# A change to a kernel

A Trainium2 kernel in raw Bass. Each change is traced through the code before it is run; then its result is given, and at the end why.

## The inputs

From the reference program:

~~~python
D_MODEL = 1024
BATCH = 1
SEQ = 512
DEPTH = 1
DEC_BATCH = 8
DEC_SEQ = 4
PAST_LEN = 2048
PAGE_SIZE = 128
ATT_HEADS = 8
ATT_KV_HEADS = 2
ATT_HEAD_DIM = 64
ATT_GROUP = ATT_HEADS // ATT_KV_HEADS
WINDOW = 128
ROPE_THETA = 10000.0
DN_HEADS = 4
DN_HEAD_DIM = 128
CONV_WIDTH = 4
DN_CHUNK = 64
MEM_LEN = 256
X_HEADS = 4
X_HEAD_DIM = D_MODEL // X_HEADS
N_KEYS = 128
N_EXPERTS = N_KEYS * N_KEYS
PEER_HEADS = 8
PEER_QDIM = 256
PEER_TOPK = 16
PEER_BLOCK = 128
LN_EPS = 1e-5
RMS_EPS = 1e-6
NEG_INF = -1e30
DEEPNORM_ALPHA = (2 * DEPTH) ** 0.25
DEEPNORM_BETA = (8 * DEPTH) ** -0.25
ATT_Q = ATT_HEADS * ATT_HEAD_DIM
ATT_KV = ATT_KV_HEADS * ATT_HEAD_DIM
DN_W = DN_HEADS * DN_HEAD_DIM
MIX_WIDTH = ATT_Q + DN_W
CONV_CH = 3 * DN_W
IN_SIZES = (ATT_Q, ATT_KV, ATT_KV, CONV_CH, DN_HEADS, DN_HEADS, DN_W)
IN_SPLITS = tuple(int(s) for s in np.cumsum(IN_SIZES)[:-1])
kernel_name = 'hymba_swa_gdn_peer_step'
~~~

The reference program's inputs, by name, type and shape:

~~~text
x_prompt: float32 [1, 512, 1024]
x_sample: float32 [8, 4, 1024]
cache_swa_k: float32 [1, 8, 128, 2, 64]
cache_swa_v: float32 [1, 8, 128, 2, 64]
state_dn: float32 [1, 8, 4, 128, 128]
state_dn_conv: float32 [1, 8, 3, 1536]
cache_mem_k: float32 [1, 8, 256, 4, 256]
cache_mem_v: float32 [1, 8, 256, 4, 256]
mem_prompt: float32 [1, 256, 1024]
w_in: float32 [1, 1024, 2824]
w_conv: float32 [1, 4, 1536]
dn_a_log: float32 [1, 4]
dn_dt_bias: float32 [1, 4]
dn_norm_g: float32 [1, 128]
attn_sinks: float32 [1, 8]
w_o: float32 [1, 1024, 1024]
ln1_g: float32 [1, 1024]
ln1_b: float32 [1, 1024]
w_cq: float32 [1, 1024, 1024]
w_ck: float32 [1, 1024, 1024]
w_cv: float32 [1, 1024, 1024]
w_co: float32 [1, 1024, 1024]
ln2_g: float32 [1, 1024]
ln2_b: float32 [1, 1024]
w_pq: float32 [1, 1024, 8, 256]
peer_keys1: float32 [1, 128, 128]
peer_keys2: float32 [1, 128, 128]
peer_u: float32 [1, 16384, 1024]
peer_v: float32 [1, 16384, 1024]
ln3_g: float32 [1, 1024]
ln3_b: float32 [1, 1024]
~~~

## The kernel

This version passes the check below. Parts that the changes do not touch are left out, as marked.

~~~python
from contextlib import ExitStack
import concourse.bass as bass
from concourse import mybir
F32 = mybir.dt.float32
F32R = mybir.dt.float32r
U32 = mybir.dt.uint32
ALU = mybir.AluOpType
ACT = mybir.ActivationFunctionType
AX = mybir.AxisListType.X
P = 128
D = 1024
KD = D // P
SEQ = 512
NB, NL = 8, 4
SAMP = NB * NL
TOK = SEQ + SAMP
HALF = TOK // 2
NT = 5
ROWS = [P, P, P, P, SAMP]
# ... lines 20 to 22 left out
MEM = 256
XH = 4
NK = 128
PH, TOPK = 8, 16
# ... lines 27 to 38 left out
K_ID = _cols(P)
K_SWA = _cols(2 * P)
K_SMP = _cols(P + SAMP)
K_UT = _cols(P)
K_ONE = _cols(P)
K_UTS = _cols(SAMP)
K_ONES = _cols(SAMP)
# ... lines 46 to 52 left out
K_SEL = _cols(SAMP)
K_N = _at
ARENA = 53200
A_CST = 0
A_X = A_CST + K_N
A_XT = A_X + NT * D
A_FREE = A_XT + KD * TOK
def constants():
# ... lines 61 to 73 left out
    same = t[:, None] // NL == t[None] // NL
# ... lines 75 to 84 left out
    inv = (np.float32(10000.0) ** (-np.arange(32, dtype=np.float32) / np.float32(32))).astype(np.float32)
# ... lines 86 to 104 left out
def words(c, at, *shape, rows=P):
    n = 1
    for s in shape:
        n *= s
    start = max(x for x in c.tensors if x <= at)
    v = c.tensors[start][0:rows, at - start:at - start + n]
    return shaped(v, *shape)
# ... lines 112 to 116 left out
def cst(c, at, n, rows=P):
    return c.tensors[0][0:rows, A_CST + at:A_CST + at + n]
def over(ap, axis, shape):
    return ap.unsqueeze(axis).broadcast_to(shape)
def bank(c, i, n=512, rows=P):
    return c.ps[0:rows, 512 * i:512 * i + n]
# ... lines 123 to 130 left out
A_RING = A_CW + CCH * 28
# ... lines 132 to 143 left out
def phase_project(c):
    nc, d = c.nc, c.dram
    xa = words(c, A_X, NT, D)
# ... lines 147 to 153 left out
    ring = words(c, A_RING, 4, KD, 520)
# ... lines 155 to 158 left out
    first, last = {}, {}
    for g, item in enumerate(plan):
        first.setdefault(item[1], g)
        last[item[1]] = g
# ... lines 163 to 278 left out
A_MIX = A_CT + NT * CONV
# ... lines 280 to 292 left out
def phase_window(c):
# ... lines 294 to 325 left out
    with nc.Block(no_gpsimd_drain=True) as block:
# ... lines 327 to 349 left out
        def _(pe):
# ... lines 351 to 393 left out
            def values(u):
                n, kv = units[u]
                halves = (0, 1) if n else (1,)
                pe.wait_ge(pt_out, u + 1)
                if u >= 2:
                    pe.wait_ge(av_out, u - 1)
                for j in range(4):
                    for h in halves:
                        v = ha[:, n - 1 + h, 640 + HD * kv:704 + HD * kv]
                        ins = pe.matmul(bank(c, 6 + u % 2)[:, HD * j:HD * j + HD], pt[:, 4 * h + j], v,
                                        start=(h == halves[0]), stop=(h == 1))
                ins.then_inc(av_done, 1)
# ... lines 406 to 440 left out
        def _(act):
# ... lines 442 to 457 left out
            def exps(u):
# ... lines 459 to 461 left out
                for j in range(4):
                    ins = act.activation(sm[:, u % 2, j, lo:], sm[:, u % 2, j, lo:], ACT.Exp, bias=nmx[:, u % 4, j:j + 1],
                                         accum_out=ssum[:, u % 4, j:j + 1])
# ... lines 465 to 476 left out
            for kv in range(2):
                act.wait_ge(masked_s, kv + 1)
                act.activation(dsk[:, kv, 0:1], dsk[:, kv, 0:1], ACT.Exp)
                act.activation(sm[:, kv, 0, 0:P + SAMP], sm[:, kv, 0, 0:P + SAMP], ACT.Exp, bias=nmx[:, kv, 0:1],
                               accum_out=ssum[:, kv, 0:1]).then_inc(expd, 1)
# ... lines 482 to 580 left out
def phase_delta(c):
# ... lines 582 to 589 left out
    at = [A_SM3]
    def small(*shape):
# ... lines 592 to 601 left out
    def unit(base, n, rows=P):
# ... lines 603 to 629 left out
    with nc.Block(no_gpsimd_drain=True) as block:
# ... lines 631 to 642 left out
        def _(pe):
            def cumulate(n):
                r = ROWS[n]
                ut, one = mask(K_UT, K_UTS, n), mask(K_ONE, K_ONES, n)
# ... lines 647 to 763 left out
        def _(act):
# ... lines 765 to 769 left out
            act.activation(beta[:], hd[:, :, 0:4], ACT.Exp, scale=-1.0).then_inc(small_act, 1)
            act.activation(alog, alog, ACT.Exp).then_inc(small_act, 1)
            act.wait_ge(betas, 1)
            act.activation(g[:], g[:], ACT.Exp, scale=-1.0).then_inc(small_act, 1)
# ... lines 774 to 777 left out
            for n in range(NT):
# ... lines 779 to 782 left out
                act.activation(total, total, ACT.Exp).then_inc(exps, 1)
                act.wait_ge(dd_set, n + 1)
                dd = x1[0:r, 512:512 + 4 * r]
                act.activation(dd, dd, ACT.Exp).then_inc(dd_exp, 1)
# ... lines 787 to 805 left out
        def _(v):
# ... lines 807 to 812 left out
            v.tensor_scalar(ss[:], ss[:], RMS_EPS, None, ALU.add).then_inc(squares, 1)
# ... lines 814 to 818 left out
            v.reciprocal(beta[:], beta[:]).then_inc(beta_set, 1)
            v.wait_ge(beta_set, 1)
            v.wait_ge(small_act, 3)
            v.tensor_scalar(g[:], g[:], 1.0, None, ALU.add).then_inc(betas, 1)
# ... lines 823 to 828 left out
            def rows(n, a, k, scale, out, heads=4):
# ... lines 830 to 832 left out
            def front(n):
                r = ROWS[n]
                v.tensor_copy(gb[0:r], over(g[0:r, n], 2, [r, 4, P])).then_inc(spread, 1)
                step(rows(n, 0, 0, ss, ct[:, n, 0:1024], 8))
            front(0)
            for n in range(NT):
# ... lines 839 to 847 left out
                v.tensor_tensor(eg[0:r, n, 4:8], gc[0:r, n, 4:8], gc[0:r, n, 0:4], ALU.subtract).then_inc(gc_out, 1)
# ... lines 849 to 859 left out
                rows(n, 0, 0, eg, qe).then_inc(prepared, 1)
# ... lines 861 to 871 left out
            def mask_a(i):
# ... lines 873 to 876 left out
                v.tensor_tensor(am[0:r, i % 2, 0:4 * r].rearrange("p (h t) -> p h t", h=4), unit(A_AT, n, r),
                                over(cst(c, K_LEV + lev * P, r, r), 1, [r, 4, r]), ALU.mult).then_inc(am_set, 1)
# ... lines 879 to 897 left out
            for n in range(4):
# ... lines 899 to 901 left out
                v.tensor_tensor(vn[:].rearrange("p h k -> p (h k)"), ct[:, n, 1024:1536], bank(c, 4), ALU.subtract).then_inc(vnew, 1)
# ... lines 903 to 911 left out
            for h in range(DNH):
# ... lines 913 to 915 left out
                v.tensor_tensor(wm[:, 1], over(unit(A_QET, 4)[:, h], 1, [P, NB, SAMP]), bm, ALU.mult).then_inc(wm_set, 1)
                if h:
                    v.wait_ge(sd, 4 + h)
                v.tensor_tensor(x1[0:SAMP].rearrange("p (b k) -> p b k", b=NB), over(ct[0:SAMP, 4, 512 + P * h:640 + P * h], 1, [SAMP, NB, DK]),
                                over(cst(c, K_BR, NB, SAMP), 2, [SAMP, NB, DK]), ALU.mult).then_inc(km_set, 1)
                v.wait_ge(ws, 5 + h)
                v.tensor_tensor(vn[0:SAMP, h], ct[0:SAMP, 4, 1024 + P * h:1152 + P * h], bank(c, 4, 512, SAMP)[:, P * h:P * h + P], ALU.subtract).then_inc(vnew, 1)
# ... lines 923 to 937 left out
            v.tensor_scalar(ms[:], ms[:], 1.0 / DK, RMS_EPS, ALU.mult, ALU.add).then_inc(root, 1)
# ... lines 939 to 949 left out
        def _(pool):
# ... lines 951 to 956 left out
            def rows(n, a, scale, k, src=None):
# ... lines 958 to 960 left out
            for n in range(NT):
# ... lines 962 to 964 left out
                rows(n, 512, eg, 4).then_inc(kg_set, 1)
# ... lines 966 to 979 left out
class LayerNorm:
    def __init__(self, c, name, gain_bias, at):
        self.c, self.xa, self.gb = c, words(c, A_X, NT, D), gain_bias
        self.stats, self.mean_var = words(c, at, NT, 12), words(c, at + NT * 12, NT, 2)
        self.gb_in, self.var_set, self.std_set, self.normed = (c.sem(name + x) for x in ("_gain_in", "_var_set", "_std_set", "_tile_done"))
    SIZE = NT * 14
# ... lines 986 to 988 left out
    def statistics(self, v, step, n):
# ... lines 990 to 995 left out
        v.tensor_scalar(mv[:, 1:2], mv[:, 1:2], LN_EPS, None, ALU.add).then_inc(self.var_set, 1)
# ... lines 997 to 1001 left out
    def finish(self, v, step, n):
# ... lines 1003 to 1010 left out
        v.tensor_tensor(x, x, self.gb[0:r, D:2 * D], ALU.add).then_inc(self.normed, 1)
def turn_x(pe, c, n, h, o):
    xa, ident, r = words(c, A_X, NT, D), cst(c, K_ID, P), ROWS[n]
    for j in range(4):
        k = 4 * h + j
        ins = pe.transpose(bank(c, o)[:, r * j:r * j + r], xa[0:r, n, P * k:P * k + P], ident[0:r, 0:r])
# ... lines 1017 to 1028 left out
L_S = L_Q + KD * TOK
# ... lines 1030 to 1041 left out
def phase_mix(c):
    nc, d = c.nc, c.dram
    xa, xt, mix = words(c, A_X, NT, D), words(c, A_XT, KD, TOK), words(c, A_MIX, NT, D)
# ... lines 1045 to 1049 left out
    last = {item[0]: g for g, item in enumerate(plan)}
# ... lines 1051 to 1056 left out
    rows = "(k p) c -> p k c"
    with nc.Block(no_gpsimd_drain=True) as block:
        @block.sync
        def _(sp):
            sp.dma_start(mem, d.mem_prompt[0].rearrange("(m p) c -> p m c", p=P)).then_inc(mem_in, 16)
            for h in range(2):
                sp.dma_start(w_o[:, :, 512 * h:512 * h + 512], d.w_o[0].rearrange(rows, p=P)[:, :, 512 * h:512 * h + 512]).then_inc(wo_in[h], 16)
            ln.load(sp, d.ln1_g, d.ln1_b)
            sp.dma_start(w_ck, d.w_ck[0].rearrange(rows, p=P)).then_inc(wck_in, 16)
            sp.wait_ge(by_act, emptied(plan, last["mix"], "act"))
            sp.dma_start(w_cv, d.w_cv[0].rearrange(rows, p=P)).then_inc(wcv_in, 16)
            sp.wait_ge(done, last["mk"] + 1)
            sp.dma_start(w_ck, d.w_cq[0].rearrange(rows, p=P)).then_inc(c.wcq_in, 16)
# ... lines 1070 to 1073 left out
            sp.dma_start(w_cv, d.w_co[0].rearrange(rows, p=P)).then_inc(c.wco_in, 16)
# ... lines 1075 to 1137 left out
        def _(v):
            step = c.dve_step.on(v)
            for i, (n, h) in enumerate(OUT_ORDER):
# ... lines 1141 to 1143 left out
                v.scalar_tensor_tensor(x, x, ALPHA, bank(c, g % 8, 512, r), ALU.mult, ALU.add).then_inc(by_dve, 1)
# ... lines 1145 to 1152 left out
X_K, X_V = R1, R1 + 2 * 2 * D
X_KT = L_MEMT
X_QM = L_G
assert MEM * XH == D and X_P + 2 * D <= R1 and X_KT + 2 * KD * MEM <= L_MKT
def phase_cross(c):
    nc, d = c.nc, c.dram
    xa, xt, ot = words(c, A_X, NT, D), words(c, A_XT, KD, TOK), words(c, A_XT, KD, TOK)
# ... lines 1160 to 1162 left out
    ks, kt = words(c, X_K, 2, 2 * D), words(c, X_KT, 2, KD * MEM)
# ... lines 1164 to 1167 left out
    mx, sums = words(c, L_S + LayerNorm.SIZE, NT, 4), words(c, L_S + LayerNorm.SIZE + 20, NT, 4)
# ... lines 1169 to 1179 left out
    with nc.Block(no_gpsimd_drain=True) as block:
# ... lines 1181 to 1295 left out
        def _(act):
# ... lines 1297 to 1337 left out
            act.copy(ot[:, :, SEQ:TOK], bank(c, 2, KD * SAMP).rearrange("p (c t) -> p c t", c=KD)).then_inc(av_out, 1)
# ... lines 1339 to 1345 left out
        def _(v):
# ... lines 1347 to 1355 left out
            def divide(n):
# ... lines 1357 to 1360 left out
                v.tensor_tensor(x, x, over(sums[0:r, n], 2, [r, XH, MEM]), ALU.mult).then_inc(prob_set, 1)
            v.wait_ge(q_out, 16)
            bm = cst(c, K_BM, NB * SAMP).rearrange("p (b t) -> p b t", b=NB)
            v.tensor_tensor(qm[:], over(q[:, :, SEQ:TOK], 1, [P, NB, KD, SAMP]), over(bm, 2, [P, NB, KD, SAMP]), ALU.mult).then_inc(qm_set, 1)
# ... lines 1365 to 1382 left out
            v.tensor_tensor(pm[:], over(ps, 1, [P, NB, 2 * XH, SAMP]), over(bm, 2, [P, NB, 2 * XH, SAMP]), ALU.mult).then_inc(pm_set, 1)
            for n in range(NT + 1):
                if n < NT:
                    r = ROWS[n]
                    for h in range(2):
                        v.wait_ge(od, 2 * n + h + 1)
                        x = xa[0:r, n, 512 * h:512 * h + 512]
                        v.scalar_tensor_tensor(x, x, ALPHA, bank(c, 4 + 2 * (n % 2) + h, 512, r), ALU.mult, ALU.add).then_inc(resid, 1)
# ... lines 1391 to 1394 left out
HI, LO = 0, 1
QUADS = P // SAMP
def plain(ap):
    return ap.bitcast(F32)
def passes3(pe, out, weights, moving, start=True, stop=True):
    last = len(weights) - 1
# ... lines 1401 to 1403 left out
        ins = pe.matmul(out, w[LO], m[HI], start=False, stop=stop and k == last)
    return ins
F_SC = A_FREE
F_SC_END = F_SC + NT * 16 * NK
# ... lines 1408 to 1413 left out
def phase_scores(c):
    nc, d = c.nc, c.dram
    xt, xr = words(c, A_XT, KD, TOK), shaped(c.xr[:, :], 2, KD, TOK)
# ... lines 1417 to 1425 left out
    PAIRS = 3
    with nc.Block(no_gpsimd_drain=True) as block:
# ... lines 1428 to 1437 left out
        def _(pe):
# ... lines 1439 to 1454 left out
            def scores(h):
# ... lines 1456 to 1458 left out
                for i in range(PAIRS):
                    if h:
                        pe.wait_ge(score_out, PAIRS * h - PAIRS + i + 1)
# ... lines 1462 to 1472 left out
        def _(act):
            for k in range(KD):
                act.copy(xr[:, HI, k], xt[:, k]).then_inc(x_hi, 1)
            act.wait_ge(keys_turned, 1)
            act.copy(keyt[:], bank(c, 7, 2 * NK).rearrange("p (i k) -> p i k", i=2)).then_inc(keys_out, 1)
            def split(h):
# ... lines 1479 to 1481 left out
                act.copy(wr[:, h % 2, HI], w[:, h % 4]).then_inc(w_hi, 1)
            split(0)
            for h in range(PH):
                if h + 1 < PH:
                    split(h + 1)
                for i in range(4):
                    act.wait_ge(q_done, 4 * h + i + 1)
                    if h >= 2 and i == 0:
                        act.wait_ge(scored, PAIRS * (h - 1))
# ... lines 1491 to 1498 left out
        def _(v):
            for k in range(KD):
                v.wait_ge(x_hi, k + 1)
                v.tensor_tensor(xr[:, LO, k], xt[:, k], plain(xr[:, HI, k]), ALU.subtract).then_inc(x_lo, 1)
            def split(h):
                v.wait_ge(w_hi, h + 1)
                v.tensor_tensor(wr[:, h % 2, LO], w[:, h % 4], plain(wr[:, h % 2, HI]), ALU.subtract).then_inc(w_lo, 1)
            split(0)
            split(1)
            for h in range(PH):
                if h + 2 < PH:
                    split(h + 2)
                for i in range(PAIRS):
                    v.wait_ge(scored, PAIRS * h + i + 1)
                    if i < 2:
                        ins = v.tensor_copy(sc[:, 2 * i:2 * i + 2, 2 * h:2 * h + 2], bank(c, 4 + i).rearrange("p (n j k) -> p n j k", n=2, j=2))
                    else:
# ... lines 1516 to 1545 stand in the diff
UNROLL = 2
def span(eng, first, stop, body):
    assert (stop - first) % UNROLL == 0
    with eng.Fori(first, stop - UNROLL + 1, UNROLL) as i:
        body(i, first % 2)
        for more in range(1, UNROLL):
            body(i + more, (first + more) % 2)
def looped(eng, first, stop, last, body):
    for i in range(first):
        body(i, i % 2)
    span(eng, first, stop, body)
    for i in range(stop, last):
# ... lines 1558 to 1593 stand in the diff
            for j in range(UG):
                group(BEFORE + tg, slot, j)
                tokens(tg, slot, j)
        looped(eng, 2, NTG - 2, NTG, body)
    with nc.Block(no_gpsimd_drain=True) as block:
        @block.sync
        def _(sp):
            def load(q, slot):
                after(sp, turned, q * (2 * UG) - 2 * UG)
                sp.dma_start(u[:, slot], u_rows[:, bass.ds(q * UG, UG)]).then_inc(u_in[slot], 16)
            def group(q, slot, b):
                if b == 0:
                    if not isinstance(q, int) or q + 1 < NQ:
                        load(q + 1, 1 - slot)
                else:
                    if not isinstance(q, int) or q > 0:
# ... lines 1610 to 1616 stand in the diff
            def tokens(tg, slot, j):
                if j == 1 and (not isinstance(tg, int) or tg > 0):
                    store_gates(tg - 1, 1 - slot)
            load(0, 0)
            for i in range(QUADS):
                sp.dma_start(xs[SAMP * i:SAMP * i + SAMP], xa[0:SAMP, 4]).then_inc(xs_in, 16)
# ... lines 1623 to 1626 left out
            for i in range(2):
                sp.wait_ge(hid_stored[i], 16 * (NQ // 2))
                sp.wait_ge(gates_stored[i], 16 * (NTG // 2))
        @block.tensor
        def _(pe):
            def turn(n, slot, b):
                for h in range(2):
                    after(pe, ut_kept, 2 * n - 1 + h)
                    for j in range(4):
                        k = 4 * h + j
                        ins = pe.transpose(bank(c, h)[:, P * j:P * j + P], u[:, slot, b, P * k:P * k + P], ident)
                    ins.then_inc(turned, 1)
# ... lines 1639 to 1651 stand in the diff
                if b == 0:
                    turn(n + 1, slot, 1)
                elif not isinstance(q, int) or q + 1 < NQ:
                    pe.wait_ge(u_in[1 - slot], loads(q + 1, 1 - slot))
                    turn(n + 1, 1 - slot, 0)
                hidden(n, b)
            def tokens(tg, slot, j):
                if isinstance(tg, int) and tg == 0 and j == 0:
                    pe.wait_ge(gates_set, 1)
                for i in range(4 * j, 4 * j + 4):
                    g = tg * QG + i
                    pe.wait_ge(hot_set, g + 1)
                    after(pe, gkept, g - 3)
                    for t in range(4):
                        k2, gated = (hot[:, i % 2, x, P * t:P * t + P] for x in (0, 2))
                        ins = pe.matmul(bank(c, 4 + i % 4)[:, P * t:P * t + P], k2, gated, start=True, stop=True)
                    ins.then_inc(made, 1)
            pe.wait_ge(u_in[0], 16)
# ... lines 1670 to 1687 stand in the diff
            def keep(n, b):
                after(act, ut_low, 2 * n - 2)
                after(act, hid_done, n - 1)
                for h in range(2):
                    act.wait_ge(turned, 2 * n + 1 + h)
                    src = bank(c, h).rearrange("p (k a) -> p k a", k=4)
                    act.copy(utr[:, b, HI, 4 * h:4 * h + 4], src)
                    act.copy(ut[:, b, 4 * h:4 * h + 4], src).then_inc(ut_kept, 1)
            def group(q, slot, b):
                n = q * UG + b
                if b == 0 or not isinstance(q, int) or q + 1 < NQ:
                    keep(n + 1, 1 - b)
# ... lines 1700 to 1706 stand in the diff
            def tokens(tg, slot, j):
# ... lines 1708 to 1714 stand in the diff
            keep(0, 0)
# ... lines 1716 to 1738 stand in the diff
                for h in range(2):
                    k = slice(4 * h, 4 * h + 4)
                    pool.wait_ge(ut_kept, 2 * n + 1 + h)
                    pool.tensor_tensor(utr[:, b, LO, k], ut[:, b, k], plain(utr[:, b, HI, k]), ALU.subtract).then_inc(ut_low, 1)
# ... lines 1743 to 1767 stand in the diff
            def best16(values, vals, idx, groups, extra):
                for half in range(2):
                    k = slice(8 * half, 8 * half + 8)
                    for g in range(groups):
                        ins = v.max(vals(g)[:, k], values(g))
# ... lines 1773 to 1783 left out
            def pick(n, extra):
                best16(lambda g: sc[:, n, g], lambda g: best[:, g], lambda g: where[:, g], 16, extra)
                v.tensor_copy(wheref, where)
                b2 = best.rearrange("p (h s) k -> p s h k", s=2)
                c3 = cand.rearrange("p h (i j) -> p h i j", i=16)
                step(v.tensor_tensor(c3, over(b2[:, 0], 3, [P, PH, 16, 16]), over(b2[:, 1], 2, [P, PH, 16, 16]), ALU.add))
                t3, p3 = (x.rearrange("p (h k) -> p h k", h=PH) for x in (top, pair))
                best16(lambda g: cand[:, g], lambda g: t3[:, g], lambda g: p3[:, g], PH, extra)
                v.tensor_scalar(hi, pair, 4, None, ALU.logical_shift_right)
                step(v.tensor_scalar(lo, pair, 15, None, ALU.bitwise_and))
# ... lines 1794 to 1800 stand in the diff
                    keys = wheref.rearrange("p (h s) k -> p s h k", s=2)[:, i]
                    step(v.tensor_tensor(h3, over(x, 2, [P, 128, 16]), over(iota[:, 0:16], 1, [P, 128, 16]), ALU.is_equal))
                    step(v.tensor_tensor(h4, h4, over(keys, 2, [P, PH, 16, 16]), ALU.mult))
                    ins = v.tensor_reduce(kept[:, n, i], h3, AX, ALU.add)
# ... lines 1805 to 1886 stand in the diff
        @block.sync
        def _(sp):
            def body(g, slot):
                for e in range(2):
                    after(sp, v_lo, (g - 1) * GB + (2 * e + 2))
                    sp.dma_start(vv[:, e], v_rows[:, bass.ds(g * GB + 2 * e, 2)]).then_inc(v_in[e], 16)
                    if e == 0:
# ... lines 1894 to 1900 stand in the diff
            def body(g, slot):
                for b in range(GB):
# ... lines 1903 to 1909 stand in the diff
                                                vr[:, slot, y, D * b + 512 * h:D * b + 512 * h + 512],
                                                start=isinstance(n, int) and n == 0 and i == 0,
# ... lines 1912 to 1917 stand in the diff
                for b in range(GB):
                    n = g * GB + b
                    after(act, out_done, n - 7)
                    if b % 2 == 0:
# ... lines 1922 to 1954 stand in the diff
        @block.sync
        def _(sp):
            ln.load(sp, d.ln3_g, d.ln3_b)
            for n in range(NT):
                sp.wait_ge(ln.normed, n + 1)
                dst = d.y_prompt[0, P * n:P * n + P] if n < 4 else d.y_sample.rearrange("b l d -> (b l) d")
                sp.dma_start(dst, xa[0:ROWS[n], n]).then_inc(stored, 16)
# ... lines 1962 to 1967 left out
        def _(v):
            step = c.dve_step.on(v)
            for n in range(NT + 1):
                if n < NT:
# ... lines 1972 to 1978 stand in the diff
                if n:
                    ln.finish(v, step, n - 1)
_INS = ["x_prompt", "x_sample", "cache_swa_k", "cache_swa_v", "state_dn", "state_dn_conv", "cache_mem_k", "cache_mem_v",
        "mem_prompt", "w_in", "w_conv", "dn_a_log", "dn_dt_bias", "dn_norm_g", "attn_sinks", "w_o", "ln1_g", "ln1_b",
        "w_cq", "w_ck", "w_cv", "w_co", "ln2_g", "ln2_b", "w_pq", "peer_keys1", "peer_keys2", "peer_u", "peer_v",
# ... lines 1984 to 1997 left out
def hymba_step(nc, dram):
    with ExitStack() as ctx:
# ... lines 2000 to 2004 left out
        c.gates_dram = nc.dram_tensor("gates", (P, NTG, NK, TG), F32)[:, :, :, :]
        c.hidden_dram = nc.dram_tensor("hidden", (P, NK, TOK), F32)[:, :, :]
        c.tensors = {0: ctx.enter_context(nc.sbuf_tensor("kept", [P, A_FREE], F32))}
# ... lines 2008 to 2053 left out
~~~

## The check

Each version is built for the chip and then run in the instruction-level simulator with its race detector on. The run must end, and the outputs must be finite and agree with the reference within bounds. A version can fail by a data race, a semaphore race, a deadlock, NaN or inf, wrong values, a read of memory that it has not written, or a refusal by the build. The simulator fills memory that was never written with NaN and refuses most reads of bytes that still belong to an earlier tile.

## Change 1, to the kernel above

~~~diff
--- before.py
+++ after.py
@@ -1516,30 +1516,41 @@
                         ins = v.tensor_copy(sc[:, 4, 2 * h:2 * h + 2], bank(c, 6, 256).rearrange("p (j k) -> p j k", j=2))
                     ins.then_inc(score_out, 1)
 TG = 32
-NTG = SEQ // TG
+DT = 3
+DN = DT * P
+GT = DT
+NTG = DN // TG
 UG = 2
 NQ = NK // UG
 QG = TG // 4
 BEFORE = NQ - NTG
-RING = 4
-PAIRS_EACH = PH * TOPK // QUADS
+PAIRS = PH * TOPK
+PAIRS_EACH = PAIRS // QUADS
+ROWSETS = PAIRS_EACH + PAIRS
 H_U = F_SC_END
 H_UT = H_U + 2 * UG * D
 H_G = A_XT
-H_C = H_G + 2 * UG * SEQ
-assert H_C + PH * 256 <= A_FREE
+H_C = H_G + 2 * UG * DN
+PICKS = H_C + PH * 256
+assert PICKS + 3 * ROWSETS <= A_FREE
 H_E = H_UT + 2 * D
 H_T = H_E
 H_V = H_E + PH * 256
 H_B = H_V + 3 * 256
 H_K = H_B + 6 * 128
 H_X = H_K + NT * 3 * 128
-H_A = H_X + D
-H_END = H_A + D
+H_R = H_X + D
+H_END = H_R + D
 F_GST = (F_SC, F_SC + NK * TG)
-F_EXP = F_SC + 2 * NK * TG
-FFN_S = H_C
-assert F_EXP + 2 * SEQ <= F_SC_END and 4 * SEQ <= PH * 256
+F_LAST = F_SC + 4 * 16 * NK
+assert 2 * NK * TG <= F_LAST - F_SC and 2 * DN <= 3 * 256 and 4 * DN <= PH * 256
+RING = 5
+EARLY_SLOTS = (F_LAST, F_LAST + D, H_R, F_SC + 3 * 16 * NK, F_SC + 3 * 16 * NK + D)
+LATE_SLOTS = (F_LAST, F_LAST + D, H_R, H_C, H_C + D)
+DOTS_PICKING = 30
+DOTS_GROUP = 6
+EARLY = PAIRS_EACH + 2 * DOTS_PICKING
+assert EARLY + NTG * DOTS_GROUP >= ROWSETS and EARLY % RING == 2
 def after(eng, sem, n):
     if not isinstance(n, int) or n > 0:
         eng.wait_ge(sem, n)
@@ -1558,36 +1569,35 @@
         body(i, i % 2)
 def loads(i, slot):
     return 16 * (i // 2 + 1) if isinstance(i, int) else (i - slot) * 8 + 16
-U_GATHER, V_GATHER, GATES_AT, GELU_AT = 15, 30, 12, 28
+SAMPLES_AT, PICK1_AT, PICK2_AT, GATES_AT = 20, 31, 42, 20
 def phase_hidden(c):
     nc, d = c.nc, c.dram
     xr = shaped(c.xr[:, :], 2, KD, TOK)
     xa, sc = words(c, A_X, NT, D), words(c, F_SC, NT, 16, NK)
-    u, ut, hid = words(c, H_U, 2, UG, D), words(c, H_UT, 2, KD, P), words(c, H_G, 2, UG, SEQ)
+    u, ut, hid = words(c, H_U, 2, UG, D), words(c, H_UT, 2, KD, P), words(c, H_G, 2, UG, DN)
     utr = shaped(c.utr[:, :], 2, 2, KD, P)
     best, where, wheref = words(c, H_V, 16, 16), words(c, H_V + 256, 256).bitcast(U32), words(c, H_V + 512, 16, 16)
     where = where.rearrange("p (g k) -> p g k", g=16)
     cand, hot16 = words(c, H_C, PH, 256), words(c, H_E, PH, 256)
     row = [words(c, H_B + 128 * i, 128) for i in range(6)]
     top, pair, hi, lo, hif, lof = row[0], row[1].bitcast(U32), row[2].bitcast(U32), row[3].bitcast(U32), row[4], row[5]
-    kept, kt = words(c, H_K, NT, 3, 128), words(c, H_T, 4, SEQ)
-    gate, inv = words(c, F_EXP, 2, SEQ)[:, 0], words(c, F_EXP, 2, SEQ)[:, 1]
+    kept, kt = words(c, H_K, NT, 3, 128), words(c, H_T, 4, DN)
+    gate, inv = words(c, H_V, DN), words(c, H_V + DN, DN)
     hot, gst = shaped(plain(c.hot[:, :]), 2, 3, 4 * P), [words(c, a, NK, TG) for a in F_GST]
     ident, iota, one_head = cst(c, K_ID, P), cst(c, K_IOTA, NK), cst(c, K_HEAD, P)
-    xs, acc, ffn_s = words(c, H_X, D), words(c, H_A, D), words(c, FFN_S, D, rows=SAMP)
-    ring = [words(c, F_SC + a, D) for a in (0, D, 4 * 16 * NK, 4 * 16 * NK + D)]
+    xs = words(c, H_X, D)
+    early, late = [words(c, a, D) for a in EARLY_SLOTS], [words(c, a, D) for a in LATE_SLOTS]
     small = plain(c.gate_hi[:, :])
-    eid, gate_s, head_sum = small[:, 0:128], small[:, 128:256], small[:, 256:264]
-    hid_s, gate_q = small[:, 264:264 + PAIRS_EACH], small[:, 296:296 + PAIRS_EACH]
-    rows_s = c.gate_hi[:, 328:328 + PAIRS_EACH].bitcast(U32)
+    eid, head_sum, gates_of = small[:, 0:PAIRS], small[:, PAIRS:PAIRS + PH], {4: small[:, 256:384], GT: small[:, 384:512]}
+    ids, hid_s, gate_q = words(c, PICKS, ROWSETS).bitcast(U32), words(c, PICKS + ROWSETS, ROWSETS), words(c, PICKS + 2 * ROWSETS, ROWSETS)
     s = c.sem
     u_in, hid_stored, gates_stored = ([s(f"{x}{i}") for i in range(2)] for x in ("expert_u_in", "hidden_stored", "gates_stored"))
     turned, ut_kept, ut_low, hid_done, gelu_done = (s("expert_" + x) for x in ("u_turned", "u_kept", "u_low_set", "hidden_done", "gelu_done"))
     picked, pairs_turned, pairs_out, exps, sums, gates_set = (s("peer_" + x) for x in (
         "tile_picked", "pairs_turned", "pairs_turned_out", "gate_exps", "gate_sums", "gates_set"))
     hot_set, hot_first, made, gkept = s("one_hots_set"), s("first_one_hots_set"), s("gates_made"), s("gates_kept")
-    xs_in, ids_set, exp_s, row_in, row_used = s("sample_x_in"), s("sample_ids_set"), s("sample_gate_exps"), [s(f"sample_row_in{i}") for i in range(RING)], s("sample_row_used")
-    gelu_s, ffn_made, ffn_out = s("sample_gelu"), s("sample_ffn_made"), s("sample_ffn_out")
+    xs_in, ids_set, exp_s, gelu_s = s("sample_x_in"), s("expert_ids_set"), s("gathered_gate_exps"), s("gathered_gelu")
+    row_in, row_used, gated_s = [s(f"expert_row_in{i}") for i in range(RING)], s("expert_row_used"), s("gathered_gates_set")
     u_rows = d.peer_u[0].rearrange("(b a) d -> a b d", a=P)
     def token_groups(eng, group, tokens):
         def body(tg, slot):
@@ -1610,7 +1620,7 @@
                         store(q - 1, 1 - slot)
             def store(q, slot):
                 sp.wait_ge(gelu_done, q * UG + UG)
-                sp.dma_start(c.hidden_dram[:, bass.ds(q * UG, UG), 0:SEQ], hid[:, slot]).then_inc(hid_stored[slot], 16)
+                sp.dma_start(c.hidden_dram[:, bass.ds(q * UG, UG), 0:DN], hid[:, slot]).then_inc(hid_stored[slot], 16)
             def store_gates(tg, slot):
                 sp.wait_ge(gkept, tg * QG + QG)
                 sp.dma_start(c.gates_dram[:, bass.ds(tg, 1)].rearrange("p g k t -> p (g k) t"), gst[slot]).then_inc(gates_stored[slot], 16)
@@ -1639,13 +1649,13 @@
             def hidden(n, b):
                 pe.wait_ge(ut_kept, 2 * n + 2)
                 after(pe, gelu_done, n - 1)
-                o = bank(c, 2 + b)
+                o = bank(c, 2 + b, DN)
                 for k in range(KD):
-                    pe.matmul(o, utr[:, b, HI, k], xr[:, HI, k, 0:SEQ], start=(k == 0), stop=False)
-                    pe.matmul(o, utr[:, b, HI, k], xr[:, LO, k, 0:SEQ], start=False, stop=False)
+                    pe.matmul(o, utr[:, b, HI, k], xr[:, HI, k, 0:DN], start=(k == 0), stop=False)
+                    pe.matmul(o, utr[:, b, HI, k], xr[:, LO, k, 0:DN], start=False, stop=False)
                 pe.wait_ge(ut_low, 2 * n + 2)
                 for k in range(KD):
-                    ins = pe.matmul(o, utr[:, b, LO, k], xr[:, HI, k, 0:SEQ], start=False, stop=(k == KD - 1))
+                    ins = pe.matmul(o, utr[:, b, LO, k], xr[:, HI, k, 0:DN], start=False, stop=(k == KD - 1))
                 ins.then_inc(hid_done, 1)
             def group(q, slot, b):
                 n = q * UG + b
@@ -1670,18 +1680,14 @@
             turn(0, 0, 0)
             looped(pe, 2, BEFORE, BEFORE, lambda q, slot: [group(q, slot, b) for b in range(UG)])
             pe.wait_ge(picked, NT)
-            pe.wait_ge(row_used, 2 * PAIRS_EACH)
-            for h in range(2):
-                ins = pe.matmul(bank(c, 6 + h, 512, SAMP), cst(c, K_SEL, SAMP), acc[:, 512 * h:512 * h + 512], start=True, stop=True)
-            ins.then_inc(ffn_made, 1)
-            for n in range(4):
+            for n in range(DT):
                 if n >= 2:
                     pe.wait_ge(pairs_out, n - 1)
                 for i in range(3):
                     ins = pe.transpose(bank(c, 4 + n % 2)[:, P * i:P * i + P], kept[:, n, i], ident)
                 ins.then_inc(pairs_turned, 1)
             pe.wait_ge(exps, 1)
-            pe.matmul(bank(c, 4), one_head, gate, start=True, stop=True).then_inc(sums, 1)
+            pe.matmul(bank(c, 4, DN), one_head, gate, start=True, stop=True).then_inc(sums, 1)
             token_groups(pe, group, tokens)
         @block.scalar
         def _(act):
@@ -1700,7 +1706,7 @@
                 if b == 0:
                     after(act, hid_stored[slot], loads(q, slot) - 16)
                 act.wait_ge(hid_done, n + 1)
-                act.activation(hid[:, slot, b], bank(c, 2 + b), ACT.Gelu_apprx_tanh).then_inc(gelu_done, 1)
+                act.activation(hid[:, slot, b], bank(c, 2 + b, DN), ACT.Gelu_apprx_tanh).then_inc(gelu_done, 1)
             def both(q, slot):
                 for b in range(UG):
                     group(q, slot, b)
@@ -1708,7 +1714,7 @@
                 if j == 0:
                     after(act, gates_stored[slot], loads(tg, slot) - 16)
                     if isinstance(tg, int) and tg == 0:
-                        act.wait_ge(row_used, 2 * PAIRS_EACH)
+                        act.wait_ge(row_used, EARLY)
                 for i in range(4 * j, 4 * j + 4):
                     act.wait_ge(made, tg * QG + (i + 1))
                     act.copy(gst[slot][:, :, 4 * i:4 * i + 4].rearrange("p k t -> p t k"), bank(c, 4 + i % 4).rearrange("p (t k) -> p t k", t=4)).then_inc(gkept, 1)
@@ -1716,23 +1722,18 @@
             for q in range(2):
                 both(q, q % 2)
             span(act, 2, GATES_AT, both)
-            act.wait_ge(ids_set, 1)
-            act.activation(gate_s, kept[:, 4, 2], ACT.Exp).then_inc(exp_s, 1)
-            span(act, GATES_AT, GELU_AT, both)
-            act.wait_ge(row_used, PAIRS_EACH)
-            act.activation(hid_s, hid_s, ACT.Gelu_apprx_tanh).then_inc(gelu_s, 1)
-            span(act, GELU_AT, BEFORE, both)
-            act.wait_ge(ffn_made, 1)
-            for h in range(2):
-                ins = act.copy(ffn_s[:, 512 * h:512 * h + 512], bank(c, 6 + h, 512, SAMP))
-            ins.then_inc(ffn_out, 1)
-            for n in range(4):
+            for i, n in enumerate((4, GT)):
+                act.wait_ge(ids_set, i + 1)
+                act.activation(gates_of[n], kept[:, n, 2], ACT.Exp).then_inc(exp_s, 1)
+            span(act, GATES_AT, BEFORE, both)
+            for n in range(DT):
                 act.wait_ge(pairs_turned, n + 1)
                 act.copy(kt[:, 0:3, tile_cols(n)], bank(c, 4 + n % 2, 3 * P).rearrange("p (i t) -> p i t", i=3)).then_inc(pairs_out, 1)
-            act.wait_ge(pairs_out, 4)
+            act.wait_ge(pairs_out, DT)
             act.activation(gate, kt[:, 2], ACT.Exp).then_inc(exps, 1)
             token_groups(act, group, tokens)
-            act.wait_ge(ffn_out, 1)
+            act.wait_ge(row_used, ROWSETS)
+            act.activation(hid_s, hid_s, ACT.Gelu_apprx_tanh).then_inc(gelu_s, 1)
         @block.gpsimd
         def _(pool):
             def split(n, b):
@@ -1743,25 +1744,34 @@
             def group(q, slot, b):
                 if b == 0 or not isinstance(q, int) or q + 1 < NQ:
                     split(q * UG + (b + 1), 1 - b)
-            def gather(table, i, no):
+            def gather(no):
+                i = no % RING
                 after(pool, row_used, no - RING + 1)
-                pool.indirect_dma_start(out=ring[no % RING], out_offset=None, in_=table,
-                                        in_offset=bass.IndirectOffsetOnAxis(ap=rows_s[:, i:i + 1], axis=0)).then_inc(row_in[no % RING], 16)
+                if no == EARLY + (3 - EARLY) % RING:
+                    pool.wait_ge(picked, NT)
+                pool.indirect_dma_start(out=(early if no < EARLY else late)[i], out_offset=None, in_=d.peer_u[0],
+                                        in_offset=bass.IndirectOffsetOnAxis(ap=ids[:, no:no + 1], axis=0)).then_inc(row_in[i], 16)
+            issued = [0]
+            def gathers(n, upto):
+                for no in range(issued[0], min(issued[0] + n, upto)):
+                    gather(no)
+                issued[0] = min(issued[0] + n, upto)
             split(0, 0)
             for q in range(BEFORE):
                 for b in range(UG):
                     group(q, q % 2, b)
-                    for i in range(2):
-                        at = 4 * (q - U_GATHER) + 2 * b + i
-                        if at == 0:
-                            pool.wait_ge(ids_set, 1)
-                            pool.wait_ge(picked, 2)
-                        if 0 <= at < PAIRS_EACH:
-                            gather(d.peer_u[0], at, at)
-                        at = 4 * (q - V_GATHER) + 2 * b + i
-                        if 0 <= at < PAIRS_EACH:
-                            gather(d.peer_v[0], at, PAIRS_EACH + at)
-            token_groups(pool, group, lambda tg, slot, j: None)
+                    if q == SAMPLES_AT and b == 0:
+                        pool.wait_ge(ids_set, 2)
+                    if q >= SAMPLES_AT:
+                        gathers(2, PAIRS_EACH)
+                    if q >= PICK1_AT:
+                        gathers(2, PAIRS_EACH + DOTS_PICKING)
+                    if q >= PICK2_AT:
+                        gathers(2, EARLY)
+            for tg in range(NTG):
+                for j in range(UG):
+                    group(BEFORE + tg, tg % 2, j)
+                    gathers(DOTS_GROUP // UG, ROWSETS)
         @block.vector
         def _(v):
             step = c.dve_step.on(v)
@@ -1794,7 +1804,7 @@
                 v.tensor_tensor(kept[:, n, 2].rearrange("p (h k) -> p h k", h=PH), t3, over(t3[:, :, 0], 2, [P, PH, 16]), ALU.subtract)
                 v.tensor_copy(hif, hi)
                 step(v.tensor_copy(lof, lo))
-                extra(2 * PAIRS_EACH)
+                extra(PAIRS)
                 for i, x in enumerate((hif, lof)):
                     h3 = hot16.rearrange("p h (k j) -> p (h k) j", j=16)
                     h4 = hot16.rearrange("p h (k j) -> p h k j", j=16)
@@ -1805,82 +1815,92 @@
                     if i == 0:
                         step(ins)
                 return ins
-            said = [0, 0]
+            said = [0]
+            def dots(upto):
+                def some(n):
+                    for no in range(said[0], min(said[0] + n, upto)):
+                        row, x = (early if no < EARLY else late)[no % RING], xs if no < PAIRS_EACH else xa[:, GT]
+                        v.wait_ge(row_in[no % RING], 16 * (no // RING + 1))
+                        v.scalar_tensor_tensor(row, row, 1.0, x, ALU.mult, ALU.mult, accum_out=hid_s[:, no:no + 1]).then_inc(row_used, 1)
+                    said[0] = max(said[0], min(said[0] + n, upto))
+                return some
             def none(n):
                 pass
-            def dots(n):
-                for i in range(said[0], min(said[0] + n, PAIRS_EACH)):
-                    v.wait_ge(row_in[i % RING], 16 * (i // RING + 1))
-                    v.scalar_tensor_tensor(ring[i % RING], ring[i % RING], 1.0, xs, ALU.mult, ALU.mult,
-                                           accum_out=hid_s[:, i:i + 1]).then_inc(row_used, 1)
-                said[0] = min(said[0] + n, PAIRS_EACH)
-            def sums_of_values(n):
-                for i in range(said[1], min(said[1] + n, PAIRS_EACH)):
-                    no = PAIRS_EACH + i
-                    v.wait_ge(row_in[no % RING], 16 * (no // RING + 1))
-                    v.wait_ge(row_used, no)
-                    if i == 0:
-                        ins = v.tensor_scalar(acc, ring[no % RING], gate_q[:, 0:1], None, ALU.mult)
-                    else:
-                        ins = v.scalar_tensor_tensor(acc, ring[no % RING], gate_q[:, i:i + 1], acc, ALU.mult, ALU.add)
-                    ins.then_inc(row_used, 1)
-                said[1] = min(said[1] + n, PAIRS_EACH)
-            pick(4, none).then_inc(picked, 1)
-            v.wait_ge(picked, 1)
-            step(v.scalar_tensor_tensor(eid, kept[:, 4, 0], float(NK), kept[:, 4, 1], ALU.mult, ALU.add))
-            for i in range(QUADS):
-                r = slice(SAMP * i, SAMP * i + SAMP)
-                ins = v.tensor_copy(rows_s[r], eid[r, PAIRS_EACH * i:PAIRS_EACH * i + PAIRS_EACH])
-            ins.then_inc(ids_set, 1)
-            pick(0, none).then_inc(picked, 1)
-            v.wait_ge(exp_s, 1)
-            g3 = gate_s.rearrange("p (h k) -> p h k", h=PH)
-            step(v.tensor_reduce(head_sum, g3, AX, ALU.add))
-            step(v.reciprocal(head_sum, head_sum))
-            step(v.tensor_tensor(g3, g3, over(head_sum, 2, [P, PH, TOPK]), ALU.mult))
+            def ids_of(n):
+                step(v.scalar_tensor_tensor(eid, kept[:, n, 0], float(NK), kept[:, n, 1], ALU.mult, ALU.add))
+                if n == GT:
+                    return v.tensor_copy(ids[:, PAIRS_EACH:], eid)
+                for i in range(QUADS):
+                    r = slice(SAMP * i, SAMP * i + SAMP)
+                    ins = v.tensor_copy(ids[r, 0:PAIRS_EACH], eid[r, PAIRS_EACH * i:PAIRS_EACH * i + PAIRS_EACH])
+                return ins
+            def divided(n, i):
+                v.wait_ge(exp_s, i + 1)
+                g3 = gates_of[n].rearrange("p (h k) -> p h k", h=PH)
+                step(v.tensor_reduce(head_sum, g3, AX, ALU.add))
+                step(v.reciprocal(head_sum, head_sum))
+                step(v.tensor_tensor(g3, g3, over(head_sum, 2, [P, PH, TOPK]), ALU.mult))
+            for i, n in enumerate((4, GT)):
+                pick(n, none).then_inc(picked, 1)
+                v.wait_ge(picked, i + 1)
+                ids_of(n).then_inc(ids_set, 1)
+            v.wait_ge(ids_set, 2)
             v.wait_ge(xs_in, 16 * QUADS)
-            v.wait_ge(picked, 2)
-            pick(1, dots).then_inc(picked, 1)
-            v.wait_ge(picked, 3)
-            pick(2, none).then_inc(picked, 1)
-            v.wait_ge(gelu_s, 1)
-            for i in range(QUADS):
-                r = slice(SAMP * i, SAMP * i + SAMP)
-                ins = v.tensor_tensor(gate_q[r], hid_s[r], gate_s[r, PAIRS_EACH * i:PAIRS_EACH * i + PAIRS_EACH], ALU.mult)
-            step(ins)
-            v.wait_ge(picked, 4)
-            pick(3, sums_of_values).then_inc(picked, 1)
+            for n in range(DT):
+                pick(n, dots(PAIRS_EACH if n == 0 else PAIRS_EACH + n * DOTS_PICKING)).then_inc(picked, 1)
+                v.wait_ge(picked, n + 3)
+                if n == 0:
+                    for i, m in enumerate((4, GT)):
+                        divided(m, i)
             v.wait_ge(sums, 1)
-            step(v.reciprocal(inv, bank(c, 4)))
+            step(v.reciprocal(inv, bank(c, 4, DN)))
             v.tensor_tensor(kt[:, 3], gate, inv, ALU.mult).then_inc(gates_set, 1)
             v.wait_ge(gates_set, 1)
-            def body(tg, slot):
+            more = dots(ROWSETS)
+            for tg in range(NTG):
                 for j in range(QG):
                     g = tg * QG + j
                     after(v, made, g - 1)
-                    k1s, k2s, gates = (over(kt[:, i, bass.ds(tg * TG + 4 * j, 4)], 2, [P, 4, P]) for i in (0, 1, 3))
+                    k1s, k2s, gates = (over(kt[:, i, TG * tg + 4 * j:TG * tg + 4 * j + 4], 2, [P, 4, P]) for i in (0, 1, 3))
                     keys = over(iota, 1, [P, 4, P])
                     k2, k1, gated = (hot[:, j % 2, x].rearrange("p (t k) -> p t k", t=4) for x in range(3))
                     v.tensor_tensor(k1, keys, k1s, ALU.is_equal).then_inc(hot_first, 1)
                     v.tensor_tensor(k2, keys, k2s, ALU.is_equal)
                     v.wait_ge(hot_first, g + 1)
                     v.tensor_tensor(gated, k1, gates, ALU.mult).then_inc(hot_set, 1)
-            looped(v, 2, NTG - 2, NTG, body)
+                    if j < DOTS_GROUP:
+                        more(1)
+            v.wait_ge(gelu_s, 1)
+            v.tensor_tensor(gate_q[:, PAIRS_EACH:], hid_s[:, PAIRS_EACH:], gates_of[GT], ALU.mult)
+            for i in range(QUADS):
+                r = slice(SAMP * i, SAMP * i + SAMP)
+                ins = v.tensor_tensor(gate_q[r, 0:PAIRS_EACH], hid_s[r, 0:PAIRS_EACH], gates_of[4][r, PAIRS_EACH * i:PAIRS_EACH * i + PAIRS_EACH], ALU.mult)
+            ins.then_inc(gated_s, 1)
+            v.wait_ge(gated_s, 1)
 GB = 4
 NG = NK // GB
 O_V = A_FREE
 O_G = O_V + 2 * 2 * D
-O_H = O_G + 2 * GB * SEQ
-O_GH = O_H + 2 * GB * SEQ
-O_END = O_GH + 2 * SEQ
+O_H = O_G + 2 * GB * DN
+O_GH = O_H + 2 * GB * DN
+V_RING = 4
+O_R = O_GH + 2 * DN
+O_END = O_R + V_RING * D
+FFN_T = A_XT
+FFN_S = FFN_T + D
+O_A = FFN_S + D
+assert O_A + D <= PICKS
 def phase_combine(c):
     nc, d = c.nc, c.dram
-    vv, gt, ht, gated = words(c, O_V, 2, 2, D), words(c, O_G, 2, NTG, GB, TG), words(c, O_H, 2, GB, SEQ), words(c, O_GH, 2, SEQ)
+    vv, gt, ht, gated = words(c, O_V, 2, 2, D), words(c, O_G, 2, NTG, GB, TG), words(c, O_H, 2, GB, DN), words(c, O_GH, 2, DN)
     vr, gr = shaped(c.vr[:, :], 2, 2, GB * D), shaped(c.gr[:, :], 2, 2, GB * TOK)
+    ring, acc, ffn_t, ffn_s = words(c, O_R, V_RING, D), words(c, O_A, D), words(c, FFN_T, D), words(c, FFN_S, D, rows=SAMP)
+    ids, gate_q = words(c, PICKS, ROWSETS).bitcast(U32), words(c, PICKS + 2 * ROWSETS, ROWSETS)
     s = c.sem
     v_in, g_in, h_in = ([s(f"{x}_in{i}") for i in range(2)] for x in ("expert_v", "gates", "hidden"))
     v_hi, v_lo, gated_set, g_hi, g_lo, out_done = (s("expert_" + x) for x in (
         "v_high_set", "v_low_set", "gated", "gated_high_set", "gated_low_set", "out_done"))
+    row_in, row_used, ffn_made, ffn_out = [s(f"value_row_in{i}") for i in range(V_RING)], s("value_row_used"), s("sample_ffn_made"), s("sample_ffn_out")
     v_rows = d.peer_v[0].rearrange("(b a) d -> a b d", a=P)
     STATIC, TAIL = 4, 2
     with nc.Block(no_gpsimd_drain=True) as block:
@@ -1894,7 +1914,7 @@
                         after(sp, g_lo, (g - 1) * GB)
                         sp.dma_start(gt[:, slot].rearrange("p g b t -> p g (b t)"),
                                      c.gates_dram[:, :, bass.ds(g * GB, GB)].rearrange("p g b t -> p g (b t)")).then_inc(g_in[slot], 16)
-                        sp.dma_start(ht[:, slot], c.hidden_dram[:, bass.ds(g * GB, GB), 0:SEQ]).then_inc(h_in[slot], 16)
+                        sp.dma_start(ht[:, slot], c.hidden_dram[:, bass.ds(g * GB, GB), 0:DN]).then_inc(h_in[slot], 16)
             looped(sp, STATIC, NG - TAIL, NG, body)
         @block.tensor
         def _(pe):
@@ -1903,7 +1923,7 @@
                     n = g * GB + b
                     pe.wait_ge(v_lo, n + 1)
                     pe.wait_ge(g_lo, n + 1)
-                    for t in range(4):
+                    for t in range(DT):
                         for i, (x, y) in enumerate(((HI, HI), (HI, LO), (LO, HI))):
                             for h in range(2):
                                 ins = pe.matmul(bank(c, 2 * t + h), gr[:, slot, x, TOK * b + P * t:TOK * b + P * t + P],
@@ -1912,6 +1932,10 @@
                                                 stop=isinstance(n, int) and n == NK - 1 and i == 2)
                     ins.then_inc(out_done, 1)
             looped(pe, STATIC, NG - TAIL, NG, body)
+            pe.wait_ge(row_used, PAIRS_EACH)
+            for h in range(2):
+                ins = pe.matmul(bank(c, 6 + h, 512, SAMP), cst(c, K_SEL, SAMP), acc[:, 512 * h:512 * h + 512], start=True, stop=True)
+            ins.then_inc(ffn_made, 1)
         @block.scalar
         def _(act):
             def body(g, slot):
@@ -1922,33 +1946,55 @@
                         act.wait_ge(v_in[b // 2], g * 16 + 16)
                     act.copy(vr[:, slot, HI, D * b:D * b + D], vv[:, b // 2, b % 2]).then_inc(v_hi, 1)
                     act.wait_ge(gated_set, n + 1)
-                    act.copy(gr[:, slot, HI, TOK * b:TOK * b + SEQ], gated[:, b % 2]).then_inc(g_hi, 1)
+                    act.copy(gr[:, slot, HI, TOK * b:TOK * b + DN], gated[:, b % 2]).then_inc(g_hi, 1)
             looped(act, STATIC, NG - TAIL, NG, body)
+            act.wait_ge(ffn_made, 1)
+            for h in range(2):
+                ins = act.copy(ffn_s[:, 512 * h:512 * h + 512], bank(c, 6 + h, 512, SAMP))
+            ins.then_inc(ffn_out, 1)
+            act.wait_ge(ffn_out, 1)
         @block.gpsimd
         def _(pool):
-            def body(g, slot):
-                for b in range(GB):
-                    pool.wait_ge(v_hi, g * GB + (b + 1))
-                    pool.tensor_tensor(vr[:, slot, LO, D * b:D * b + D], vv[:, b // 2, b % 2], plain(vr[:, slot, HI, D * b:D * b + D]),
-                                       ALU.subtract).then_inc(v_lo, 1)
-            looped(pool, STATIC, NG - TAIL, NG, body)
+            for no in range(ROWSETS):
+                after(pool, row_used, no - V_RING + 1)
+                pool.indirect_dma_start(out=ring[:, no % V_RING], out_offset=None, in_=d.peer_v[0],
+                                        in_offset=bass.IndirectOffsetOnAxis(ap=ids[:, no:no + 1], axis=0)).then_inc(row_in[no % V_RING], 16)
         @block.vector
         def _(v):
-            def body(g, slot):
-                v.wait_ge(g_in[slot], loads(g, slot))
-                v.wait_ge(h_in[slot], loads(g, slot))
+            added = [0]
+            def values(upto):
+                for no in range(added[0], min(upto, ROWSETS)):
+                    row, into, g = ring[:, no % V_RING], acc if no < PAIRS_EACH else ffn_t, gate_q[:, no:no + 1]
+                    v.wait_ge(row_in[no % V_RING], 16 * (no // V_RING + 1))
+                    after(v, row_used, no)
+                    if no in (0, PAIRS_EACH):
+                        ins = v.tensor_scalar(into, row, g, None, ALU.mult)
+                    else:
+                        ins = v.scalar_tensor_tensor(into, row, g, into, ALU.mult, ALU.add)
+                    ins.then_inc(row_used, 1)
+                added[0] = max(added[0], min(upto, ROWSETS))
+            for g in range(NG):
+                slot = g % 2
                 for b in range(GB):
                     n = g * GB + b
+                    v.wait_ge(v_hi, n + 1)
+                    v.tensor_tensor(vr[:, slot, LO, D * b:D * b + D], vv[:, b // 2, b % 2], plain(vr[:, slot, HI, D * b:D * b + D]),
+                                    ALU.subtract).then_inc(v_lo, 1)
+                    if b == 0:
+                        v.wait_ge(g_in[slot], loads(g, slot))
+                        v.wait_ge(h_in[slot], loads(g, slot))
                     after(v, g_lo, n - 1)
                     v.tensor_tensor(gated[:, b % 2].rearrange("p (g t) -> p g t", t=TG), ht[:, slot, b].rearrange("p (g t) -> p g t", t=TG),
                                     gt[:, slot, :, b], ALU.mult).then_inc(gated_set, 1)
+                    values(-(-(n - 1) * ROWSETS // (NK - 4)))
                     v.wait_ge(g_hi, n + 1)
-                    v.tensor_tensor(gr[:, slot, LO, TOK * b:TOK * b + SEQ], gated[:, b % 2], plain(gr[:, slot, HI, TOK * b:TOK * b + SEQ]),
+                    v.tensor_tensor(gr[:, slot, LO, TOK * b:TOK * b + DN], gated[:, b % 2], plain(gr[:, slot, HI, TOK * b:TOK * b + DN]),
                                     ALU.subtract).then_inc(g_lo, 1)
-            looped(v, STATIC, NG - TAIL, NG, body)
+            values(ROWSETS)
+            v.wait_ge(row_used, ROWSETS)
 def phase_finish(c):
     nc, d = c.nc, c.dram
-    xa, ffn_s = words(c, A_X, NT, D), words(c, FFN_S, D, rows=SAMP)
+    xa, gathered = words(c, A_X, NT, D), {GT: words(c, FFN_T, D), 4: words(c, FFN_S, D, rows=SAMP)}
     ln = LayerNorm(c, "ln3", words(c, A_FREE, 2 * D), A_FREE + 2 * D)
     resid, stored = c.sem("ffn_residual_set"), c.sem("y_stored")
     with nc.Block(no_gpsimd_drain=True) as block:
@@ -1972,7 +2018,7 @@
                     r = ROWS[n]
                     for h in range(2):
                         x = xa[0:r, n, 512 * h:512 * h + 512]
-                        more = bank(c, 2 * n + h) if n < 4 else ffn_s[:, 512 * h:512 * h + 512]
+                        more = bank(c, 2 * n + h) if n < DT else gathered[n][:, 512 * h:512 * h + 512]
                         v.scalar_tensor_tensor(x, x, ALPHA, more, ALU.mult, ALU.add).then_inc(resid, 1)
                     v.wait_ge(resid, 2 * n + 2)
                     ln.statistics(v, step, n)
~~~

### Trace

1. The hunks in order.
   - Constants: DT=3, DN=384, NTG=12, BEFORE=52, ROWSETS=160, PICKS, F_LAST, five-slot EARLY_SLOTS/LATE_SLOTS, EARLY=92.
   - phase_hidden names: `gate`/`inv` move to H_V, `ids`/`hid_s`/`gate_q` to PICKS, semaphores regrouped.
   - The hidden store, PE, ACT: 384 tokens instead of 512; the sample FFN matmul leaves this phase.
   - Pool: `gather(no)` and `gathers(n, upto)` with the counter `issued`.
   - DVE: `dots(upto)`, pick order 4, 3, 0, 1, 2; dots inside token groups.
   - phase_combine: Pool gathers peer_v into a ring of 4, DVE takes the low split and `values`; PE and ACT do the sample sum at the end.
   - phase_finish: tiles 3 and 4 read FFN_T and FFN_S.

2. Spaces. H_G=A_XT takes 2·2·384=1536 words, H_C 2048, so PICKS=A_XT+3584 and its end is A_XT+4064. A_FREE is A_XT+8·544=A_XT+4352, so it fits. F_LAST=F_SC+8192; two gate stages of 4096 end there, and two rows of 1024 end at F_SC+10240=F_SC_END. `gate` and `inv` take 768 words at H_V, which is the 3·256 that best/where/wheref hold during the picks. `kt` takes 1536 of 2048. H_END is unchanged. O_END grows from 13312 to 15104 words above O_V; the allocation up to O_END and the size of `gate_hi` (now read up to 512) stand in left-out lines, so they stay open.

3. Are the early slots free? Slots 0, 1 are sc tile 4, slots 3, 4 are sc tile 3 (F_SC+6144 on), slot 2 is H_R. Pool waits `pool.wait_ge(ids_set, 2)` at q=20, and the second ids_set follows pick(3), itself after pick(4). Both score tiles are consumed by then. This closes.

4. Late slots. Slots 3, 4 become H_C and H_C+D, the `cand` area. The guard is `no == EARLY + (3 - EARLY) % RING`: (3−92)%5=1, so no=93, slot 93%5=3. Row 92 uses slot 2, unchanged. Row 93 waits picked≥5, so `cand` is free before it. Gate stage 1 covers F_SC+4096..8191 and so the old slots 3, 4; ACT waits `row_used, EARLY` before its first copy. The design holds if gathers 0..91 are each issued once.

5. Run the Pool counter. `gathers(n, upto)` issues `range(issued[0], min(issued[0] + n, upto))` and then sets `issued[0] = min(issued[0] + n, upto)`. At q=20..27 two calls per q, two rows each, give 32 rows; issued=32. Through q=30, gathers(2, 32) is empty and leaves 32.

6. At q=31, b=0, gathers(2, 32): empty, issued=32. Then gathers(2, 62) issues 32 and 33; issued=34. At q=31, b=1, the first call is again gathers(2, 32). Can it move the counter backwards? range(34, min(36, 32)=32) is empty, but the assignment gives min(36, 32)=32. Nothing takes a max here, whereas `dots` does: `said[0] = max(said[0], min(said[0] + n, upto))`. So gathers(2, 62) then issues 32 and 33 a second time, and the same happens at each b up to q=41.

7. At q=42 the three calls give: reset to 32; rows 32, 33; then gathers(2, 92) rows 34, 35; issued=36. The next b resets to 32 and repeats 32..35. This goes on to q=51. Rows 36..91 are not issued in the main loop at all.

8. What orders the repeats? Row 32 goes to slot 2 (H_R) and its only guard is `after(pool, row_used, no - RING + 1)`, that is row_used≥28. That is met by the sample dots in pick(0), and it stays met for each repeat. Pool never waits for row_in of slot 2 either. The first gather of row 32 and the second therefore write the same 1024 words per partition with no wait between. The Trainium skill, in its DMA page, says that two DMAs through the same engine are not ordered in completion and that only the completion semaphore gives an order.

9. Against DVE. Dot 32 in pick(1) waits `row_in[2] ≥ 16·7=112`. Slot 2 got rows 2, 7, 12, 17, 22, 27 (96) and the first copy of 32 brings 112. DVE then does `scalar_tensor_tensor(row, row, 1.0, x, ...)`, reading and writing slot 2 in place. The repeated gathers of row 32 write the same bytes, and a repeat needs row_used≥28, not ≥33. Nothing orders the repeat with the dot, whichever comes first in time. Row 33 in slot 3 is the same case, from q=31.

10. Semaphore side. Repeated increments also raise row_in[2] beyond 112; a later wait for row 37 (16·8=128) could be met by the second copy of row 32. This is a further consequence, met after the overlapping writes.

11. Does the run end? DVE in pick(1) wants rows up to 61. Rows 32..35 are served, 34 and 35 only after q=42. Row 36 needs slot 1 at 16·8=128, but rows 1, 6, .., 31 are seven gathers, 112. Row 36 would come from the first `gathers(3, ROWSETS)` after the `group(52, 0)` split, which waits ut_kept for n=105. ACT produces that inside its token_groups, after `pairs_turned`, and PE sends that after `pe.wait_ge(picked, NT)`, which needs pick(1). This is a cycle, so a hang would follow if the run got so far.

12. The other places, briefly. Token group dots: 12 groups, DVE up to 6 each, total 92+72≥160, consistent with Pool's 6 per group if the counter were right. PSUM banks: `bank(c, 4, DN)` for sums and `bank(c, 2 + b, DN)` for hidden are narrower than before. In combine, banks 0..5 hold three tiles, and banks 6, 7 are used for the sample sum, so they are disjoint. `values` waits row_used for the in-place accumulation before each addition; PE waits row_used≥32 for acc. Combine Pool waits row_used≥no−3 for its ring of 4, and there no counter resets. These close.

13. The weighing. The fault is the reset of `issued`, certain from the static Python loop. Its first effect, at q=31 b=1, is a repeated gather into H_R and F_SC+6144 with no order against the previous gather or the DVE dot. The hang at row 36 comes later, around q=52. Wrong rows would come later still. The forecast is that the race detector stops the run on those slots; a hang is the second possibility.

Verdict before the run: it fails with a data race (chance of passing: 3 in 100).

### Result

The version failed with a data race.

~~~text
RaceCondition: Single-core race (core 0)
WRITE(experts) without proper synchronization with prior op WRITE(experts) that updates expert_row_in2 to 112, but this WRITE only waited on expert_row_in2 >= 96 since its last clear or decrement (21 increments before that are not counted). Both are SDMA packets (numbered per (queue, engine) ring, over the whole run, in the order their producers registered them): prior is packets on SWDGE queue 0 (qPoolDynamic) engines 0,1,2,3,4,5,6,7,8,9,10,11,12,13,14,15 (#32 on engine 0); current is packets on SWDGE queue 0 (qPoolDynamic) engines 0,1,2,3,4,5,6,7,8,9,10,11,12,13,14,15 (#34 on engine 0): same [cut]
Prior Instruction I-8525 :  PL DMACopy out=[dt.float32@experts_set+12672:[[13696, 128], [1, 1024]]] in=[dt.float32@peer_u_set:[[1024, 16384], [1, 1024]], dt.uint32@kept_set+11368:[[12104, 128], [1, 1]], R[Pool_last_index_8523]] queue=qPoolDynamic mode=Copy oob_is_err=True cce_op=AluOpType.bypass single_packet=False ant_dge_precooked=False  update:S[expert_row_in2]+=16
Current Instruction I-8537 :  PL DMACopy out=[dt.float32@experts_set+12672:[[13696, 128], [1, 1024]]] in=[dt.float32@peer_u_set:[[1024, 16384], [1, 1024]], dt.uint32@kept_set+11368:[[12104, 128], [1, 1]], R[Pool_last_index_8535]] queue=qPoolDynamic mode=Copy oob_is_err=True cce_op=AluOpType.bypass single_packet=False ant_dge_precooked=False  update:S[expert_row_in2]+=16
~~~

## Trying a fix

Steps 5, 6 and 8 found it: `gathers(2, PAIRS_EACH)` sets `issued` back to 32. Both messages' instructions write `experts_set+12672`, H_R, with the index at `kept_set+11368`, row 32. The repeat still waits only for `expert_row_in2` at 96; the first copy makes 112. The message is cut.

~~~diff
--- before.py
+++ after.py
@@ -1756,5 +1756,5 @@
                 for no in range(issued[0], min(issued[0] + n, upto)):
                     gather(no)
-                issued[0] = min(issued[0] + n, upto)
+                issued[0] = max(issued[0], min(issued[0] + n, upto))
             split(0, 0)
             for q in range(BEFORE):
~~~

With `max`, an exhausted limit leaves `issued` alone: 32 rows by q=27, 62 by q=38, 92 by q=49, then 68 more within the 72 calls of the token groups. Each row is issued once, so `row_used` orders every slot reuse and the cycle at row 36 goes. `dots` and `values` already take a maximum. The new risk is code the race hid: the late slots, the three DVE dots per Pool half-group, and the combine phase; the counts recounted there close. Chance of passing: 84 in 100.

The patched version passed the check.

The run confirms the cure: with `max`, each row is gathered once; it was not run on a chip. It gives up nothing of the change, and `dots` and `values` need no mending. The forecast's "72 calls" is wrong: `gathers(DOTS_GROUP // UG, ROWSETS)` runs 24 times, with room for 72 rows. Nor are there "three DVE dots per Pool half-group": `if j < DOTS_GROUP` gives four, then two.

## Why change 1 failed

A gather may refill a slot only after that slot's last gather has completed and its row has been used. By the Trainium skill's DMA page, sharing an engine or queue does not order two writes. Before the change, `at` was computed from `q`, `b` and `i`, so no row came twice.

The repeats carry the same row, so this write pair may leave right data. By the code a chip would still hang, as step 11 traces.

The trace in hindsight. The forecast was right. Steps 6 and 8 decided it, and both hold. The result settles the first overlap; the hang of step 11 was not run. Step 10's early wait for row 37 could not be reached in the failing version, because DVE takes its dots in order and stops at dot 36. In the patched version the main loop issues rows up to 91, so that cycle is gone. Step 2 left the sizes of left-out lines open; the simulator's run shows that the build accepted them.

To carry over. When a static counter is advanced by several calls with different upper limits, run it by hand past the point where the smallest limit is used up, and check that it cannot fall and reissue DMAs into a slot.
